# Reordering of the vector engine's per-expert work in the MoE loop, with the scaling of context and latent output rows split and signalled separately

A Trainium2 kernel in raw Bass, reviewed for correctness before it was run.

## The reference

~~~python
import math
import jax, jax.numpy as jnp
from jax import lax
import numpy as np
D_MODEL = 1024
BATCH = 1
SEQ = 128
DEPTH = 1
DEC_BATCH = 1
DEC_SEQ = 1024
PAST_LEN = 128
GRID_W = 64
D_MIX = D_MODEL
D_POOL = D_MIX // 2
D_LRU = D_MIX - D_POOL
D_IN = D_POOL + 2 * D_LRU
POOL_WINDOWS = (2, 4, 8, 16)
N_POOL_GROUPS = len(POOL_WINDOWS)
POOL_GROUP_W = D_POOL // N_POOL_GROUPS
N_LRU_HEADS = 8
LRU_HEAD_DIM = D_LRU // N_LRU_HEADS
CONV_W = 4
CONV_LEFT = CONV_W // 2
LRU_C = 8.0
N_EXPERTS = 16
EC_FACTOR = 2
D_EXPERT = 1024
N_MOD = 6
EPS = 1e-6
kernel_name = "hybrid_pool_rglru_ec_diffusion_step"
def _rmsnorm(x, g):
    xf = x.astype(jnp.float32)
    y = xf * lax.rsqrt(jnp.mean(xf * xf, axis=-1, keepdims=True) + EPS)
    return (y * g.astype(jnp.float32)).astype(x.dtype)
def _window_mean(u, w, axis):
    u0 = jnp.moveaxis(u, axis, 0)
    L = u0.shape[0]
    uf = u0.astype(jnp.float32)
    cs = jnp.concatenate([jnp.zeros_like(uf[:1]), jnp.cumsum(uf, axis=0)], axis=0)
    t = jnp.arange(L)
    lo = jnp.clip(t - w // 2, 0, L)
    hi = jnp.clip(t + (w - w // 2), 0, L)
    cnt = (hi - lo).astype(jnp.float32).reshape((L,) + (1,) * (u0.ndim - 1))
    m = (cs[hi] - cs[lo]) / cnt
    return jnp.moveaxis(m.astype(u.dtype), 0, axis)
def _pool_mixer(u, rows, w_pool, pool_scale):
    B, L, _ = u.shape
    ug = u.reshape(B, L, N_POOL_GROUPS, POOL_GROUP_W)
    outs = []
    for g, w in enumerate(POOL_WINDOWS):
        x_g = ug[:, :, g, :]
        if rows is None:
            m = _window_mean(x_g, w, 1)
        else:
            grid = x_g.reshape(B, rows, GRID_W, POOL_GROUP_W)
            m = _window_mean(_window_mean(grid, w, 2), w, 1).reshape(B, L, POOL_GROUP_W)
        outs.append(m - x_g)
    d = jnp.stack(outs, axis=2)
    y = jnp.einsum('blgc,gcd->blgd', d, w_pool).reshape(B, L, D_POOL)
    return y * pool_scale
def _conv_centred(x, w_conv, b_conv):
    L = x.shape[1]
    xp = jnp.pad(x, ((0, 0), (CONV_LEFT, CONV_W - 1 - CONV_LEFT), (0, 0)))
    y = b_conv
    for k in range(CONV_W):
        y = y + w_conv[k] * xp[:, k:k + L, :]
    return y
def _lin_combine(e1, e2):
    a1, b1 = e1
    a2, b2 = e2
    return a1 * a2, a2 * b1 + b2
def _rglru(xc, w_a, b_a, w_x, b_x, lam, h0, reverse):
    B, L, C = xc.shape
    xh = xc.reshape(B, L, N_LRU_HEADS, LRU_HEAD_DIM)
    r = jax.nn.sigmoid(jnp.einsum('blhi,hij->blhj', xh, w_a) + b_a).reshape(B, L, C)
    i = jax.nn.sigmoid(jnp.einsum('blhi,hij->blhj', xh, w_x) + b_x).reshape(B, L, C)
    log_a = -LRU_C * r.astype(jnp.float32) * jax.nn.softplus(-lam.astype(jnp.float32))
    a = jnp.exp(log_a)
    mult = jnp.sqrt(jnp.maximum(-jnp.expm1(2.0 * log_a), 0.0))
    b = mult * (i * xc).astype(jnp.float32)
    A, Bc = lax.associative_scan(_lin_combine, (a, b), axis=1, reverse=reverse)
    return A * h0.astype(jnp.float32)[:, None, :] + Bc
def _ec_moe(h, w_router, w_exp_gate, w_exp_up, w_exp_down):
    B, L, D = h.shape
    N = B * L
    flat = h.reshape(N, D)
    aff = jax.nn.softmax(jnp.einsum('nd,de->ne', flat, w_router).astype(jnp.float32), axis=-1)
    cap = EC_FACTOR * N // N_EXPERTS
    g, idx = lax.top_k(aff.T, cap)
    xs = flat[idx]
    hid = jax.nn.silu(jnp.einsum('ecd,edf->ecf', xs, w_exp_gate)) * jnp.einsum('ecd,edf->ecf', xs, w_exp_up)
    out = jnp.einsum('ecf,efd->ecd', hid, w_exp_down) * g[..., None].astype(h.dtype)
    y = jnp.zeros((N, D), h.dtype).at[idx.reshape(-1)].add(out.reshape(-1, D))
    return y.reshape(B, L, D)
def _layer(x, mod, h0, rows, p, want_state):
    shift1, scale1, gate1, shift2, scale2, gate2 = jnp.split(mod, N_MOD, axis=-1)
    hn = _rmsnorm(x, p['g_norm_mix']) * (1 + scale1) + shift1
    proj = jnp.einsum('bld,dk->blk', hn, p['w_in'])
    u_pool = proj[..., :D_POOL]
    u_lru = proj[..., D_POOL:D_POOL + D_LRU]
    u_gate = proj[..., D_POOL + D_LRU:]
    y_pool = _pool_mixer(u_pool, rows, p['w_pool'], p['pool_scale'])
    xc = _conv_centred(u_lru, p['w_conv'], p['b_conv'])
    hf = _rglru(xc, p['w_gate_a'][0], p['b_gate_a'][0], p['w_gate_x'][0], p['b_gate_x'][0], p['lru_lambda'][0], h0[:, 0], False)
    hb = _rglru(xc, p['w_gate_a'][1], p['b_gate_a'][1], p['w_gate_x'][1], p['b_gate_x'][1], p['lru_lambda'][1], h0[:, 1], True)
    y_lru = jax.nn.gelu(u_gate) * (hf + hb).astype(x.dtype)
    mix = jnp.einsum('blk,kd->bld', jnp.concatenate([y_pool, y_lru], axis=-1), p['w_out'])
    x = x + gate1 * mix
    hn2 = _rmsnorm(x, p['g_norm_ffn']) * (1 + scale2) + shift2
    x = x + gate2 * _ec_moe(hn2, p['w_router'], p['w_exp_gate'], p['w_exp_up'], p['w_exp_down'])
    if want_state:
        st = jnp.stack([hf[:, -1], hb[:, 0]], axis=1).astype(x.dtype)
        return x, st
    return x, None
def setup_inputs(seed: int = 0) -> dict:
    key = jax.random.key(seed)
    ks = jax.random.split(key, 32)
    f32 = jnp.float32
    nrm = lambda k, shape, s: jax.random.normal(k, shape, f32) * s
    u = jax.random.uniform(ks[20], (DEPTH, 2, D_LRU), f32, 0.9, 0.999)
    sig = u ** (1.0 / LRU_C)
    lam = jnp.log(sig) - jnp.log1p(-sig)
    return {
        'x_prompt': nrm(ks[0], (BATCH, SEQ, D_MODEL), 1.0),
        'x_sample': nrm(ks[1], (DEC_BATCH, DEC_SEQ, D_MODEL), 1.0),
        'state_rglru': nrm(ks[2], (DEC_BATCH, DEPTH, 2, D_LRU), 0.5),
        'c': nrm(ks[3], (DEC_BATCH, D_MODEL), 1.0),
        'c_ctx': nrm(ks[4], (D_MODEL,), 1.0),
        'w_mod': nrm(ks[5], (DEPTH, D_MODEL, N_MOD * D_MODEL), 0.5 * D_MODEL ** -0.5),
        'b_mod': nrm(ks[6], (DEPTH, N_MOD * D_MODEL), 0.01),
        'g_norm_mix': 1.0 + nrm(ks[7], (DEPTH, D_MODEL), 0.02),
        'g_norm_ffn': 1.0 + nrm(ks[8], (DEPTH, D_MODEL), 0.02),
        'w_in': nrm(ks[9], (DEPTH, D_MODEL, D_IN), D_MODEL ** -0.5),
        'w_pool': nrm(ks[10], (DEPTH, N_POOL_GROUPS, POOL_GROUP_W, POOL_GROUP_W), POOL_GROUP_W ** -0.5),
        'pool_scale': 0.5 + nrm(ks[11], (DEPTH, D_POOL), 0.1),
        'w_conv': nrm(ks[12], (DEPTH, CONV_W, D_LRU), CONV_W ** -0.5),
        'b_conv': nrm(ks[13], (DEPTH, D_LRU), 0.01),
        'w_gate_a': nrm(ks[14], (DEPTH, 2, N_LRU_HEADS, LRU_HEAD_DIM, LRU_HEAD_DIM), LRU_HEAD_DIM ** -0.5),
        'b_gate_a': nrm(ks[15], (DEPTH, 2, N_LRU_HEADS, LRU_HEAD_DIM), 0.01),
        'w_gate_x': nrm(ks[16], (DEPTH, 2, N_LRU_HEADS, LRU_HEAD_DIM, LRU_HEAD_DIM), LRU_HEAD_DIM ** -0.5),
        'b_gate_x': nrm(ks[17], (DEPTH, 2, N_LRU_HEADS, LRU_HEAD_DIM), 0.01),
        'lru_lambda': lam,
        'w_out': nrm(ks[18], (DEPTH, D_MIX, D_MODEL), D_MIX ** -0.5),
        'w_router': nrm(ks[19], (DEPTH, D_MODEL, N_EXPERTS), D_MODEL ** -0.5),
        'w_exp_gate': nrm(ks[21], (DEPTH, N_EXPERTS, D_MODEL, D_EXPERT), D_MODEL ** -0.5),
        'w_exp_up': nrm(ks[22], (DEPTH, N_EXPERTS, D_MODEL, D_EXPERT), D_MODEL ** -0.5),
        'w_exp_down': nrm(ks[23], (DEPTH, N_EXPERTS, D_EXPERT, D_MODEL), D_EXPERT ** -0.5),
        'g_final': 1.0 + nrm(ks[24], (D_MODEL,), 0.02),
    }
def reference(x_prompt, x_sample, state_rglru, c, c_ctx, w_mod, b_mod, g_norm_mix, g_norm_ffn, w_in, w_pool, pool_scale, w_conv, b_conv, w_gate_a, b_gate_a, w_gate_x, b_gate_x, lru_lambda, w_out, w_router, w_exp_gate, w_exp_up, w_exp_down, g_final):
    B = x_prompt.shape[0]
    rows = x_sample.shape[1] // GRID_W
    h0_ctx = jnp.zeros((B, 2, D_LRU), x_prompt.dtype)
    xp = x_prompt
    xs = x_sample
    states = []
    for l in range(DEPTH):
        p = {
            'g_norm_mix': g_norm_mix[l], 'g_norm_ffn': g_norm_ffn[l], 'w_in': w_in[l],
            'w_pool': w_pool[l], 'pool_scale': pool_scale[l], 'w_conv': w_conv[l], 'b_conv': b_conv[l],
            'w_gate_a': w_gate_a[l], 'b_gate_a': b_gate_a[l], 'w_gate_x': w_gate_x[l], 'b_gate_x': b_gate_x[l],
            'lru_lambda': lru_lambda[l], 'w_out': w_out[l], 'w_router': w_router[l],
            'w_exp_gate': w_exp_gate[l], 'w_exp_up': w_exp_up[l], 'w_exp_down': w_exp_down[l],
        }
        mod_ctx = (jnp.einsum('d,dk->k', jax.nn.silu(c_ctx), w_mod[l]) + b_mod[l])[None, None, :]
        mod_lat = (jnp.einsum('bd,dk->bk', jax.nn.silu(c), w_mod[l]) + b_mod[l])[:, None, :]
        xp, st = _layer(xp, mod_ctx, h0_ctx, None, p, True)
        xs, _ = _layer(xs, mod_lat, state_rglru[:, l], rows, p, False)
        states.append(st)
    y_prompt = _rmsnorm(xp, g_final)
    y_sample = _rmsnorm(xs, g_final)
    new_state_rglru = jnp.stack(states, axis=1)
    return (y_prompt, y_sample, new_state_rglru)
_drawn_inputs = setup_inputs
def setup_inputs(seed=0):
    import zlib
    import numpy as np
    out = dict(_drawn_inputs(seed))
    spreads = {}
    factors = {'state_rglru': 2.879,
     'g_norm_mix': 5.114,
     'g_norm_ffn': 8.0,
     'pool_scale': 2.851,
     'b_gate_a': 8.0,
     'b_gate_x': 8.0,
     'g_final': 2.857}
    for name, (base, spread) in spreads.items():
        noise = np.random.default_rng([zlib.crc32(name.encode()), seed]).standard_normal(out[name].shape)
        drawn = base * np.exp(spread * noise) if base else spread * noise
        out[name] = __import__('jax').numpy.asarray(drawn.astype(out[name].dtype))
    for name, factor in factors.items():
        out[name] = (out[name] * factor).astype(out[name].dtype)
    return out
~~~

## The kernel before

This version passed the check below.

Parts that the change does not touch are left out, as marked.

~~~python
from contextlib import ExitStack
import numpy as np
import concourse.bass as bass
from concourse import mybir
D = 1024
P = 128
KC = D // P
N_LAT, N_CTX = 1024, 128
T = N_LAT + N_CTX
NT = T // P
CTX_TILE = NT - 1
SEG = T // 3
GRID_W, GRID_H = 64, N_LAT // 64
PAD = 8
PW = GRID_W + 2 * PAD
PH = GRID_H + 2 * PAD
NG = 4
LC = 4
CONV_W = 4
NE, CAP_L, CAP_C = 16, 128, 16
CAP = CAP_L + CAP_C
EPS = 1e-6
UW = 256
UN = KC * UW
RAW = 6
SPLIT = 4
UPE = 12
ROWS = {}
# ... lines 29 to 36 left out
def hybrid_step_kernel(nc, x_prompt, x_sample, state_rglru, c, c_ctx, w_mod, b_mod, g_norm_mix, g_norm_ffn,
# ... lines 38 to 41 left out
    ACT = mybir.ActivationFunctionType
    ALU = mybir.AluOpType
    AX = mybir.AxisListType
# ... lines 45 to 52 left out
    JOB = {j: n for n, j in enumerate(j for j in order if j[0] != "M")}
    NJOBS = len(JOB)
    POOL_ORDER = (3, 2, 1, 0)
    IN_CHUNK = {"P": 0, "L": 4, "E": 8}
    units = [("mod", u) for u in range(NMOD1)]
    for j in order:
        if j[0] == "M":
            units.append(("mod", NMOD1 + j[1]))
        elif j[0] in IN_CHUNK:
            u = ("in", (IN_CHUNK[j[0]] + j[1]) // 2)
            if u not in units:
                units.append(u)
    units += [("out", u) for u in range(D // UW)]
    UNIT = {u: n for n, u in enumerate(units)}
# ... lines 67 to 72 left out
    h_rows = nc.dram_tensor("h_rows", [T, D], f32).ap()
    y_rows = nc.dram_tensor("y_rows", [T, D], f32).ap()
    ctx = ExitStack()
    phase1, phase2, moe, last = ExitStack(), ExitStack(), ExitStack(), ExitStack()
    def sb(name, shape, dt=f32, stack=ctx):
        return stack.enter_context(nc.sbuf_tensor(name, shape, dt))
    def sem(name):
        return ctx.enter_context(nc.semaphore(name))
    with ctx:
        ps = ctx.enter_context(nc.psum_tensor("ps", [P, 8, 512], f32))
# ... lines 83 to 107 left out
        si_lat, si_ctx = sb("si_lat", [CAP_L, 1], u32), sb("si_ctx", [CAP_C, 1], u32)
        sg_lat, sg_ctx = sb("sg_lat", [CAP_L, 1]), sb("sg_ctx", [CAP_C, 1])
        y_t = sb("y_t", [P, KC, T], stack=phase1)
        h_t = sb("h_t", [P, KC, T], stack=phase1)
        h_flat = h_t[:, :, :].rearrange("p k t -> p (k t)")
        bc = h_flat[:, 0:6 * D].rearrange("p (v s d) -> p v s d", v=3, s=2)
        g2 = h_flat[:, 7 * D:9 * D].rearrange("p (s d) -> p s d", s=2)
        x_in_stack = ExitStack()
        x_in = sb("x_in", [P, NT, D], stack=x_in_stack)
# ... lines 117 to 123 left out
        UL, UC = 2, N_LAT + 5
# ... lines 125 to 133 left out
        NI = GRID_W + GRID_H + N_CTX
# ... lines 135 to 151 left out
        sb("g2_kept", [P, 2 * D], stack=moe)
        x_l = sb("x_l", [CAP_L, D], stack=moe)
        x_c = sb("x_c", [CAP_C, D], stack=moe)
        xt = sb("xt", [P, KC, 2, CAP], f32r, stack=moe)
        gate_f = sb("gate_f", [P, 2, 2, CAP], stack=moe)
        gate_s = sb("gate_s", [P, 2, 2, CAP], stack=moe)
        up_f = sb("up_f", [P, 2, CAP], stack=moe)
        hid_f = sb("hid_f", [P, 2, 2, CAP], stack=moe)
        hid = sb("hid", [P, KC, 2, CAP], f32r, stack=moe)
        down = sb("down", [P, KC, CAP], stack=moe)
        o_l = sb("o_l", [CAP_L, D], stack=moe)
        o_c = sb("o_c", [CAP_C, D], stack=moe)
        moe.close()
        y_end = sb("y_end", [P, NT, D], stack=last)
        junk2 = sb("junk2", [P, D], stack=last)
        g_fin = sb("g_fin", [P, D], stack=last)
        last.close()
        loaded = [sem(f"unit_loaded_{i}") for i in range(RAW)]
        rows_loaded, ident_loaded = sem("rows_loaded"), sem("ident_loaded")
        x_loaded = [sem(f"x_loaded_{t}") for t in range(NT)]
        small_loaded = sem("small_loaded")
        res_loaded = [sem(f"res_loaded_{i}") for i in range(2)]
        ones_ready = sem("ones_ready")
        vecs_turned, vecs_ready, silu_ready = sem("vecs_turned"), sem("vecs_ready"), sem("silu_ready")
        mods_done, mod1_ready, mod2_ready = sem("mods_done"), sem("mod1_ready"), sem("mod2_ready")
        mod_rows_ready, mod1_turned, part_ready = sem("mod_rows_ready"), sem("mod1_turned"), sem("part_ready")
        half_ready, sq_ready, rstd_ready, xn_ready = sem("half_ready"), sem("sq_ready"), sem("rstd_ready"), sem("xn_ready")
        job_done, job_read = sem("job_done"), sem("job_read")
        lam_act, lam_dve, rate_ready = sem("lam_act"), sem("lam_dve"), sem("rate_ready")
        pads_ready, up_ready, conv_done = sem("pads_ready"), sem("up_ready"), sem("conv_done")
        decay_ready, scan_done, gelu_used = sem("decay_ready"), sem("scan_done"), sem("gelu_used")
        box_ready, pooled = sem("box_ready"), sem("pooled")
        diag_ready, rows_spread, rows_kept = sem("diag_ready"), sem("rows_spread"), sem("rows_kept")
        state_turned, state_kept, state_stored = sem("state_turned"), sem("state_kept"), sem("state_stored")
        act_step, dve_step, pool_step = sem("act_step"), sem("dve_step"), sem("pool_step")
        mix_done, mix_read, x1_ready = sem("mix_done"), sem("mix_read"), sem("x1_ready")
        sq2_ready, rstd2_ready, xn2_ready, hn2_ready = sem("sq2_ready"), sem("rstd2_ready"), sem("xn2_ready"), sem("hn2_ready")
        h_stored = [sem(f"h_stored_{i}") for i in range(2)]
        y_stored = [sem(f"y_stored_{i}") for i in range(2)]
        hn2_turned, hn2_t_ready, logits_done = sem("hn2_turned"), sem("hn2_t_ready"), sem("logits_done")
        max_ready, exp_ready, probs_ready = sem("max_ready"), sem("exp_ready"), sem("probs_ready")
        probs_turned, aff_ready = sem("probs_turned"), sem("aff_ready")
        top_ready, top_turned, routed = sem("top_ready"), sem("top_turned"), sem("routed")
        gi_ready, gathered, x_turned, xt_hi, xt_lo = (sem("gather_index_ready"), sem("gathered"), sem("x_turned"),
                                                      sem("xt_hi"), sem("xt_lo"))
        hi_done, lo_done, unit_done = sem("hi_done"), sem("lo_done"), sem("unit_done")
        psum_read, silu_done, mul_done = sem("psum_read"), sem("silu_done"), sem("mul_done")
        hid_hi, hid_lo = sem("hid_hi"), sem("hid_lo")
        rows_turned, out_scaled, scattered = sem("rows_turned"), sem("out_scaled"), sem("scattered")
        si_ready = sem("scatter_index_ready")
        paused = sem("paused")
        y_loaded = [sem(f"y_loaded_{t}") for t in range(NT)]
        g_fin_loaded = sem("g_fin_loaded")
        sq3_ready, rstd3_ready, end_ready, stored = sem("sq3_ready"), sem("rstd3_ready"), sem("end_ready"), sem("stored")
        SMALL = 16 * 11
        LAG = 3
        def vec(name):
            a, b = ROWS[name]
            return vecs[:, a:b]
        def stream(t):
            return 1 if t == CTX_TILE else 0
        def unit_source(kind, u):
            w = {"mod": w_mod, "in": w_in, "out": w_out}[kind]
            return w[0, :, u * UW:(u + 1) * UW].rearrange("(k p) n -> p k n", p=P)
        def x_tile(t):
            return x_prompt[0, :, :] if t == CTX_TILE else x_sample[0, t * P:(t + 1) * P, :]
        def out_tile(t):
            return y_prompt[0, :, :] if t == CTX_TILE else y_sample[0, t * P:(t + 1) * P, :]
        TILES = [CTX_TILE] + list(range(NT - 1))
        block = ctx.enter_context(nc.Block())
        @block.sync
        def _(sp):
            def wait_used(n):
                kind, u = units[n]
                if kind == "mod" and u < NMOD1:
                    sp.wait_ge(mods_done, u + 1)
                elif kind == "mod":
                    sp.wait_ge(part_ready, u - NMOD1 + 1)
                elif kind == "in":
                    sp.wait_ge(job_done, 1 + max(JOB[(x, k)] for x, a in IN_CHUNK.items() for k in range(4)
                                                 if (a + k) // 2 == u))
                else:
                    sp.wait_ge(mix_done, NT)
            def load_unit(n):
                kind, u = units[n]
                if n >= RAW:
                    wait_used(n - RAW)
                sp.dma_start(raw[:, slot(n), :, :], unit_source(kind, u)).then_inc(loaded[slot(n)], 16)
            for n in range(MOE0):
                load_unit(n)
            def load_residual(s):
                if s >= 2:
                    sp.wait_ge(x1_ready, s - 1)
                else:
                    sp.wait_ge(scan_done, 2 * LC)
                    sp.wait_ge(job_read, NJOBS)
                    sp.wait_ge(gelu_used, LC)
                    sp.wait_ge(pooled, NG)
                sp.dma_start(x_res[:, s % 2, :], x_tile(TILES[s])).then_inc(res_loaded[s % 2], 16)
            EXPERTS = {"g": w_exp_gate, "u": w_exp_up, "d": w_exp_down}
            def load_expert(e, j):
                kind, k = ("gu"[j % 2], j // 2) if j < 8 else ("d", j - 8)
                first = not isinstance(e, int)
                w = EXPERTS[kind]
                src = w[0, bass.ds(e, 1), :, k * UW:(k + 1) * UW] if first else w[0, e:e + 1, :, k * UW:(k + 1) * UW]
# ... lines 257 to 287 left out
        def _(act):
# ... lines 289 to 392 left out
            for q in range(16):
                v, s, h = q // 4, q // 2 % 2, q % 2
                dst = bc[:, v, s, :] if v < 3 else g2[:, s, :]
                act.wait_ge(rows_spread, q + 1)
                act.activation(dst[:, 512 * h:512 * h + 512], ps[:, 6 + q % 2, :], ACT.Copy).then_inc(rows_kept, 1)
# ... lines 398 to 422 left out
            def split_high(e, j):
                m = e * UPE + j
                load_base = e * (16 * UPE // RAW)
                act.wait_ge(loaded[slot(MOE0 + j)], load_base + loads(MOE0 + j))
                if not (isinstance(e, int) and e == 0 and j < SPLIT):
                    act.wait_ge(unit_done, m + (1 - SPLIT))
                act.activation(split[:, j % SPLIT, 0, :, :], raw[:, slot(MOE0 + j), :, :], ACT.Copy).then_inc(hi_done, 1)
            def hidden_high(e, k):
                act.wait_ge(mul_done, e * 4 + (k + 1))
                if not (isinstance(e, int) and e == 0):
                    act.wait_ge(unit_done, e * UPE)
                act.activation(hid[:, 2 * k:2 * k + 2, 0, :], hid_f[:, k % 2, :, :], ACT.Copy).then_inc(hid_hi, 1)
            def after_product(e, j):
                if j < 8 and j % 2 == 0:
                    k = j // 2
                    act.wait_ge(psum_read, e * UPE + (j + 1))
                    if not (isinstance(e, int) and e == 0 and k < 2):
                        act.wait_ge(mul_done, e * 4 + (k - 1))
                    act.activation(gate_s[:, k % 2, :, :], gate_f[:, k % 2, :, :], ACT.Silu).then_inc(silu_done, 1)
# ... lines 442 to 445 left out
            def input_high(e):
# ... lines 447 to 450 left out
                act.activation(xt[:, :, 0, CAP_L:CAP], ps[:, 0, 0:KC * CAP_C].rearrange("p (k n) -> p k n", k=KC),
                               ACT.Copy).then_inc(xt_hi, 1)
            def expert(e, is_first, is_last):
                for j in range(UPE):
                    if not (is_first and j < LAG):
                        split_high(e, j)
                    if j >= LAG:
                        after_product(e, j - LAG)
                    if j == 7 + LAG and not is_last:
                        input_high(e + 1)
            act.wait_ge(hn2_ready, NT)
            act.wait_ge(mix_done, NT)
            for j in range(LAG):
                split_high(0, j)
            input_high(0)
# ... lines 466 to 474 left out
        def _(pool):
# ... lines 476 to 483 left out
            def root(norm, t, ready, done):
                pool.wait_ge(ready, t + 1)
                link(pool.tensor_scalar(rstd[:, norm, t:t + 1], sumsq[:, norm, t:t + 1], 1.0 / D, EPS, ALU.mult, ALU.add))
                pool.tensor_tensor(rstd[:, norm, t:t + 1], rstd[:, norm, t:t + 1], half[:, :], ALU.pow).then_inc(done, 1)
            for t in range(NT):
# ... lines 489 to 549 left out
            def pause(before):
                if not (isinstance(before, int) and before == 0):
                    pool.wait_ge(paused, before)
                pool.tensor_tensor(spare[:, 1:2], spare[:, 0:1], spare[:, 0:1], ALU.add).then_inc(paused, 1)
            def gather(e, paused_before):
                if not (isinstance(e, int) and e == 0):
                    pool.wait_ge(x_turned, e)
                pool.wait_ge(gi_ready, e + 1)
# ... lines 558 to 562 left out
            def scatter(e, paused_before):
                pool.wait_ge(out_scaled, e + 1)
                pause(paused_before)
                pool.indirect_dma_start(y_rows, bass.IndirectOffsetOnAxis(ap=si_lat[:, :], axis=0), o_l[:, :], None,
                                        compute_op=ALU.add).then_inc(scattered, 16)
                pool.indirect_dma_start(y_rows, bass.IndirectOffsetOnAxis(ap=si_ctx[:, :], axis=0), o_c[:, :], None,
# ... lines 569 to 580 left out
        def _(dve):
# ... lines 582 to 591 left out
            for t in range(NT):
                dve.wait_ge(rstd_ready, t + 1)
                dve.tensor_scalar(x_in[:, t, :], x_in[:, t, :], rstd[:, 0, t:t + 1], None, ALU.mult).then_inc(xn_ready, 1)
            dve.wait_ge(lam_act, 1)
            dve.tensor_scalar(lam_t[:, 2, :], lam_t[:, 1, :], 1.0, None, ALU.add).then_inc(lam_dve, 1)
# ... lines 597 to 602 left out
            link(dve.tensor_tensor(lam_t[:, 3, :], lam_t[:, 3, :], lam_t[:, 5, :], ALU.add))
            link(dve.tensor_tensor(lam_t[:, 3, :], lam_t[:, 3, :], lam_t[:, 4, :], ALU.mult))
            link(dve.tensor_tensor(lam_t[:, 3, :], lam_t[:, 3, :], lam_t[:, 1, :], ALU.mult))
            link(dve.tensor_scalar(lam_t[:, 0, :], vec("lam"), -1.0, 0.0, ALU.mult, ALU.max))
            link(dve.tensor_tensor(lam_t[:, 0, :], lam_t[:, 0, :], lam_t[:, 3, :], ALU.add))
            link(dve.tensor_scalar(rate[:, 0, :], lam_t[:, 0, :], 4.0, None, ALU.mult))
            dve.tensor_scalar(rate[:, 1, :], lam_t[:, 0, :], -8.0, None, ALU.mult).then_inc(rate_ready, 1)
            def add_bias(a, b):
                v = vecs[:, a:b].unsqueeze(2).broadcast_to([P, b - a, 2])
                link(dve.tensor_tensor(mod[:, a:b, :], ps[:, 6, 2 * a:2 * b].rearrange("p (k s) -> p k s", s=2), v, ALU.add))
            def one_plus_scale(a, g):
                return dve.scalar_tensor_tensor(out=scale_a[:, :, :], in0=mod[:, a:a + KC, :], scalar=1.0,
                                                in1=vec(g).unsqueeze(2).broadcast_to([P, KC, 2]),
                                                op0=ALU.add, op1=ALU.mult)
            for u in range(0, NMOD1, 2):
                dve.wait_ge(mods_done, u + 2)
# ... lines 619 to 626 left out
            SEQS = ((UL, 0, N_LAT), (UC, N_LAT, N_CTX))
            def conv(k):
# ... lines 629 to 632 left out
                for o, a, n in SEQS:
                    u = up[:, o - 2:o - 2 + n]
                    link(dve.tensor_scalar(xc[:, k % 2, a:a + n], u, vecs[:, w0 + k:w0 + k + 1],
                                           vec("b_conv")[:, k:k + 1], ALU.mult, ALU.add))
                for tap in range(1, CONV_W):
                    for i, (o, a, n) in enumerate(SEQS):
                        u = up[:, o - 2 + tap:o - 2 + tap + n]
                        ins = dve.scalar_tensor_tensor(out=xc[:, k % 2, a:a + n], in0=u,
                                                       scalar=vecs[:, w0 + LC * tap + k:w0 + LC * tap + k + 1],
                                                       in1=xc[:, k % 2, a:a + n], op0=ALU.mult, op1=ALU.add)
                        if tap == CONV_W - 1 and i == 1:
                            ins.then_inc(conv_done, 1)
                        elif i == 1:
                            link(ins)
            def scan(k, r):
                d = 2 * k + r
                m = r * LC + k
                dve.wait_ge(decay_ready, d + 1)
                link(dve.tensor_tensor(i_b[:, :], i_b[:, :], xc[:, k % 2, :], ALU.mult))
                link(dve.scalar_tensor_tensor(out=tau[:, :], in0=r_a[:, :], scalar=1.0, in1=tau[:, :],
                                              op0=ALU.add, op1=ALU.mult))
                link(dve.tensor_tensor(i_b[:, :], i_b[:, :], tau[:, :], ALU.mult))
                dst = y_t[:, LC + k, :] if r == 0 else tau[:, :]
                for n, (a, b) in enumerate(((0, N_LAT), (N_LAT, T))):
# ... lines 657 to 659 left out
                    start = states[:, m:m + 1] if n == 0 else 0.0
                    link(dve.tensor_tensor_scan(run(dst), run(r_a[:, :]), run(i_b[:, :]), start, ALU.mult, ALU.add))
                end = T - 1 if r == 0 else N_LAT
                link(dve.tensor_copy(st_out[:, m:m + 1], dst[:, end:end + 1]))
# ... lines 664 to 668 left out
            def pooling(g):
# ... lines 670 to 675 left out
                by_row = inv[:, g, GRID_W:GRID_W + GRID_H].unsqueeze(2).broadcast_to([P, GRID_H, GRID_W])
                link(dve.tensor_tensor(d, s, by_col, ALU.mult))
                link(dve.tensor_tensor(d, d, by_row, ALU.mult))
                link(dve.tensor_tensor(d, d, pad_l[:, q % 2, :, PAD:PAD + GRID_W], ALU.subtract))
                dc = y_t[:, g, N_LAT:T]
                link(dve.tensor_tensor(dc, box_c[g % 2][:, PAD:PAD + N_CTX], inv[:, g, GRID_W + GRID_H:NI], ALU.mult))
                dve.tensor_tensor(dc, dc, pad_c[:, q % 2, PAD:PAD + N_CTX], ALU.subtract).then_inc(pooled, 1)
            def gated(k):
                dve.wait_ge(job_read, JOB[("E", k)] + 1)
                dve.tensor_tensor(y_t[:, LC + k, :], y_t[:, LC + k, :], gelu[:, 0:T], ALU.mult).then_inc(gelu_used, 1)
            def modulate(u):
                n = UNIT[("mod", NMOD1 + u)]
# ... lines 688 to 690 left out
                for k in range(KC):
                    for s in range(2):
                        w, dst = raw[:, slot(n), k, :], part[:, u % 2, s, :]
                        if k == 0:
                            ins = dve.tensor_scalar(dst, w, silu_c[:, k, s:s + 1], None, ALU.mult)
                        else:
                            dve.wait_ge(dve_step, steps[0] - 1)
                            ins = dve.scalar_tensor_tensor(out=dst, in0=w, scalar=silu_c[:, k, s:s + 1], in1=dst,
                                                           op0=ALU.mult, op1=ALU.add)
                        if k == KC - 1 and s == 1:
                            dve.wait_ge(dve_step, steps[0])
                            ins.then_inc(part_ready, 1)
# ... lines 703 to 748 left out
            for q in range(16):
# ... lines 750 to 754 left out
                dve.tensor_tensor(box[q % 2][:, 0:512].rearrange("p (k n) -> p k n", k=4),
                                  ident[:, :].unsqueeze(1).broadcast_to([P, 4, P]),
                                  src[:, 4 * h:4 * h + 4].unsqueeze(2).broadcast_to([P, 4, P]), ALU.mult)\
                   .then_inc(diag_ready, 1)
            dve.wait_ge(rows_kept, 16)
            for s in range(NT + 5):
                if s < NT:
# ... lines 762 to 768 left out
                    dve.tensor_tensor(x1[:, s % 2, :], ps[:, b:b + 2, :].rearrange("p b n -> p (b n)"),
                                      bc[:, 0, stream(t), :], ALU.mult).then_inc(mix_read, 1)
                    dve.wait_ge(mix_read, s + 1)
                    dve.tensor_tensor(x1[:, s % 2, :], x1[:, s % 2, :], x_res[:, s % 2, :], ALU.add).then_inc(x1_ready, 1)
                    dve.wait_ge(xn2_ready, s + 1)
                    link(dve.tensor_tensor(hn2[:, s % 2, :], hn2[:, s % 2, :], bc[:, 1, stream(t), :], ALU.mult))
                    dve.tensor_tensor(hn2[:, s % 2, :], hn2[:, s % 2, :], bc[:, 2, stream(t), :], ALU.add)\
                       .then_inc(hn2_ready, 1)
# ... lines 777 to 781 left out
                if 0 <= s - 3 < NT:
                    t = s - 3
                    dve.wait_ge(exp_ready, t + 1)
                    link(dve.reciprocal(prob_inv[:, t:t + 1], prob_sum[:, t:t + 1]))
                    dve.tensor_scalar(probs[:, t, :], probs[:, t, :], prob_inv[:, t:t + 1], None, ALU.mult)\
                       .then_inc(probs_ready, 1)
                if 0 <= s - 4 < NT:
# ... lines 789 to 813 left out
            dve.wait_ge(routed, 4)
            def column(x, e):
                return x[:, e:e + 1] if isinstance(e, int) else x[:, bass.ds(e, 1)]
            def gather_index(e):
                dve.wait_ge(routed, 4)
                dve.tensor_copy(gi_lat[:, :], column(i_lat, e))
                dve.tensor_copy(gi_ctx[:, :], column(i_ctx, e)).then_inc(gi_ready, 1)
            def split_low(e, j):
                dve.wait_ge(hi_done, e * UPE + (j + 1))
                dve.tensor_tensor(split[:, j % SPLIT, 1, :, :], raw[:, slot(MOE0 + j), :, :],
                                  split[:, j % SPLIT, 0, :, :].bitcast(f32), ALU.subtract).then_inc(lo_done, 1)
            def hidden_low(e, k):
                dve.wait_ge(hid_hi, e * 4 + (k + 1))
                dve.tensor_tensor(hid[:, 2 * k:2 * k + 2, 1, :], hid_f[:, k % 2, :, :],
                                  hid[:, 2 * k:2 * k + 2, 0, :].bitcast(f32), ALU.subtract).then_inc(hid_lo, 1)
            def after_product(e, j):
                dve.wait_ge(unit_done, e * UPE + (j + 1))
                k = j // 2 if j < 8 else j - 8
                dst = down[:, 2 * k:2 * k + 2, :] if j >= 8 else up_f[:, :, :] if j % 2 else gate_f[:, k % 2, :, :]
                b = 2 * (j % 3)
                dve.tensor_reduce(dst, ps[:, b:b + 2, 0:2 * CAP].rearrange("p c (h n) -> p c n h", h=2), AX.X, ALU.add)\
                   .then_inc(psum_read, 1)
                if j < 8 and j % 2:
                    if k > 0:
                        hidden_low(e, k - 1)
                    dve.wait_ge(silu_done, e * 4 + (k + 1))
                    dve.wait_ge(psum_read, e * UPE + (j + 1))
                    dve.tensor_tensor(hid_f[:, k % 2, :, :], up_f[:, :, :], gate_s[:, k % 2, :, :], ALU.mult)\
                       .then_inc(mul_done, 1)
                    if k == 3:
                        hidden_low(e, 3)
            def input_low(e):
                dve.wait_ge(xt_hi, e + 1)
                for h in range(2):
                    dve.tensor_tensor(xt[:, 4 * h:4 * h + 4, 1, 0:CAP_L], ps[:, 6 + h, :].rearrange("p (k n) -> p k n", k=4),
                                      xt[:, 4 * h:4 * h + 4, 0, 0:CAP_L].bitcast(f32), ALU.subtract)
                dve.tensor_tensor(xt[:, :, 1, CAP_L:CAP], ps[:, 0, 0:KC * CAP_C].rearrange("p (k n) -> p k n", k=KC),
                                  xt[:, :, 0, CAP_L:CAP].bitcast(f32), ALU.subtract).then_inc(xt_lo, 1)
            def scatter_index(e):
                dve.wait_ge(routed, 4)
                dve.tensor_copy(si_lat[:, :], column(i_lat, e))
                dve.tensor_copy(si_ctx[:, :], column(i_ctx, e))
                dve.tensor_copy(sg_lat[:, :], column(g_lat, e))
                dve.tensor_copy(sg_ctx[:, :], column(g_ctx, e)).then_inc(si_ready, 1)
            def scale_rows(e):
                dve.wait_ge(si_ready, e + 1)
                dve.wait_ge(rows_turned, e + 1)
                for h in range(2):
                    a, b = 512 * h, 512 * h + 512
                    dve.scalar_tensor_tensor(out=o_l[:, a:b], in0=ps[:, 6 + h, :], scalar=sg_lat[:, 0:1],
                                             in1=g2[:, 0, a:b], op0=ALU.mult, op1=ALU.mult)
                    ins = dve.scalar_tensor_tensor(out=o_c[:, a:b], in0=ps[0:CAP_C, 4 + h, :], scalar=sg_ctx[:, 0:1],
                                                   in1=g2[0:CAP_C, 1, a:b], op0=ALU.mult, op1=ALU.mult)
                ins.then_inc(out_scaled, 1)
            def expert(e, is_first, is_last):
                for j in range(UPE):
                    if j == 1 and not is_last:
                        gather_index(e + 1)
                    if j == 1 and not is_first:
                        scatter_index(e - 1)
                    if j == LAG + 1 and not is_first:
                        scale_rows(e - 1)
                    if j == UPE - 1 and not is_first:
                        dve.wait_ge(scattered, e * 32)
                    if not (is_first and j < LAG):
                        split_low(e, j)
                    if j >= LAG:
                        after_product(e, j - LAG)
                    elif not is_first:
                        after_product(e - 1, j - LAG + UPE)
                    if j == 7 + LAG and not is_last:
                        input_low(e + 1)
            gather_index(0)
            for j in range(LAG):
                split_low(0, j)
            input_low(0)
            expert(0, True, False)
            with dve.Fori(1, NE - 1) as e:
                expert(e, False, False)
            expert(NE - 1, False, True)
            for j in range(UPE - LAG, UPE):
                after_product(NE - 1, j)
            scatter_index(NE - 1)
            scale_rows(NE - 1)
            dve.wait_ge(g_fin_loaded, 16)
            for t in range(NT):
                dve.wait_ge(rstd3_ready, t + 1)
                dve.scalar_tensor_tensor(out=y_end[:, t, :], in0=y_end[:, t, :], scalar=rstd[:, 2, t:t + 1],
                                         in1=g_fin[:, :], op0=ALU.mult, op1=ALU.mult).then_inc(end_ready, 1)
        @block.tensor
        def _(pe):
            pe.wait_ge(ident_loaded, 16)
            pe.wait_ge(rows_loaded, 16 * (len(ROWS) + 1))
            pe.transpose(ps[:, 7, 0:P], rows_in[:, :], ident[:, :]).then_inc(vecs_turned, 1)
            pe.transpose(ps[:, 7, P:P + 8], rows_st[:, :], ident[0:8, 0:8]).then_inc(vecs_turned, 1)
            pe.wait_ge(silu_ready, 1)
            for u in range(NMOD1):
                n = UNIT[("mod", u)]
                pe.wait_ge(loaded[slot(n)], loads(n))
                for k in range(KC):
                    ins = pe.matmul(ps[0:2, u // 2, (u % 2) * UW:(u % 2 + 1) * UW], silu_c[:, k, :], raw[:, slot(n), k, :],
                                    start=(k == 0), stop=(k == KC - 1))
                ins.then_inc(mods_done, 1)
            for ch in range(2 * NMOD1):
                pe.wait_ge(mod_rows_ready, ch // 4 + 1)
                ins = pe.transpose(ps[:, 6, 2 * ch:2 * ch + 2], mod_rows[:, ch * P:(ch + 1) * P], ident[0:2, 0:2])
            ins.then_inc(mod1_turned, 1)
            def modulate(u):
                pe.wait_ge(part_ready, u + 1)
                for i in range(2):
                    for s in range(2):
                        col = 2 * (2 * (NMOD1 + u) + i) + s
                        ins = pe.matmul(ps[:, 6, col:col + 1], part[:, u % 2, s, i * P:(i + 1) * P], ones[:, 0:1],
                                        start=True, stop=True)
                ins.then_inc(mods_done, 1)
            for job in order:
                if job[0] == "M":
                    if job[1] == 0:
                        pe.wait_ge(mod1_ready, 1)
                        pe.wait_ge(ones_ready, 1)
# ... lines 934 to 1011 left out
                    if t >= 1:
                        pe.wait_ge(exp_ready, t)
                    for k in range(KC):
                        ins = pe.matmul(ps[:, 6, 0:NE], hn2_t[:, t % 2, k, :], w_r[:, k, :],
                                        start=(k == 0), stop=(k == KC - 1))
                    ins.then_inc(logits_done, 1)
                if 0 <= s - 4 < NT:
                    t = s - 4
                    pe.wait_ge(probs_ready, t + 1)
                    if t >= 1:
                        pe.wait_ge(aff_ready, t)
                    pe.transpose(ps[0:NE, 7, 0:P], probs[:, t, :], ident[:, :]).then_inc(probs_turned, 1)
            pe.wait_ge(top_ready, 1)
            pe.transpose(ps[:, 4, 0:NE], top_l[:, :], ident[0:NE, 0:NE]).then_inc(top_turned, 1)
            pe.transpose(ps[:, 4, NE:2 * NE], top_lf[:, :], ident[0:NE, 0:NE]).then_inc(top_turned, 1)
            pe.transpose(ps[0:CAP_C, 4, 2 * NE:3 * NE], top_c[:, :], ident[0:NE, 0:NE]).then_inc(top_turned, 1)
            pe.transpose(ps[0:CAP_C, 4, 3 * NE:4 * NE], top_cf[:, :], ident[0:NE, 0:NE]).then_inc(top_turned, 1)
            def turn_input(e):
                pe.wait_ge(gathered, e * 32 + 32)
                if not (isinstance(e, int) and e == 0):
                    pe.wait_ge(psum_read, e * UPE - 5)
                    if not (isinstance(e, int) and e == 1):
                        pe.wait_ge(out_scaled, e - 1)
                for k in range(KC):
                    pe.transpose(ps[:, 6 + k // 4, (k % 4) * P:(k % 4 + 1) * P], x_l[:, k * P:(k + 1) * P], ident[:, :])
                for k in range(KC):
                    ins = pe.transpose(ps[:, 0, k * CAP_C:(k + 1) * CAP_C], x_c[:, k * P:(k + 1) * P],
                                       ident[0:CAP_C, 0:CAP_C])
                ins.then_inc(x_turned, 1)
            def turn_rows(e):
                pe.wait_ge(psum_read, e * UPE + UPE)
                if isinstance(e, int) and e == NE - 1:
                    pe.wait_ge(out_scaled, e)
                else:
                    pe.wait_ge(xt_lo, e + 2)
                for k in range(KC):
                    pe.transpose(ps[:, 6 + k // 4, (k % 4) * P:(k % 4 + 1) * P], down[:, k, 0:CAP_L], ident[:, :])
                for k in range(KC):
                    ins = pe.transpose(ps[0:CAP_C, 4 + k // 4, (k % 4) * P:(k % 4 + 1) * P], down[:, k, CAP_L:CAP],
                                       ident[:, :])
                ins.then_inc(rows_turned, 1)
            def product(e, j, is_last):
                pe.wait_ge(lo_done, e * UPE + (j + 1))
                some = not (isinstance(e, int) and e == 0)
                if some or j >= 3:
                    pe.wait_ge(psum_read, e * UPE + (j - 2))
                if j == 0:
                    pe.wait_ge(xt_lo, e + 1)
                if j == 2 and some:
                    pe.wait_ge(out_scaled, e)
                if j == 8:
                    pe.wait_ge(hid_lo, e * 4 + 3)
                if j == 9 and not is_last:
                    pe.wait_ge(xt_lo, e + 2)
                src = xt if j < 8 else hid
                for i in range(2):
                    out = ps[:, 2 * (j % 3) + i, :]
                    for c in range(KC):
                        if j == 8 and i == 0 and c == KC - 2:
                            pe.wait_ge(hid_lo, e * 4 + 4)
                        pe.matmul(out[:, 0:2 * CAP], split[:, j % SPLIT, 0, c, i * P:(i + 1) * P],
                                  src[:, c, :, :].rearrange("p h n -> p (h n)"), start=(c == 0), stop=False)
                        ins = pe.matmul(out[:, 0:CAP], split[:, j % SPLIT, 1, c, i * P:(i + 1) * P], src[:, c, 0, :],
                                        start=False, stop=(c == KC - 1))
                ins.then_inc(unit_done, 1)
            def expert(e, is_first, is_last):
                for j in range(UPE):
                    product(e, j, is_last)
                    if j == 0 and not is_first:
                        turn_rows(e - 1)
                    if j == 7 and not is_last:
                        turn_input(e + 1)
            pe.wait_ge(routed, 4)
            turn_input(0)
            expert(0, True, False)
            with pe.Fori(1, NE - 1) as e:
                expert(e, False, False)
            expert(NE - 1, False, True)
            turn_rows(NE - 1)
_INS = ["x_prompt", "x_sample", "state_rglru", "c", "c_ctx", "w_mod", "b_mod", "g_norm_mix", "g_norm_ffn", "w_in",
        "w_pool", "pool_scale", "w_conv", "b_conv", "w_gate_a", "b_gate_a", "w_gate_x", "b_gate_x", "lru_lambda",
        "w_out", "w_router", "w_exp_gate", "w_exp_up", "w_exp_down", "g_final"]
_OUTS = [((1, N_CTX, D), "float32"), ((1, N_LAT, D), "float32"), ((1, 1, 2, LC * P), "float32")]
def window_counts():
    out = np.zeros((NG, GRID_W + GRID_H + N_CTX), np.float32)
    for g in range(NG):
        w, at = 2 ** (g + 1), 0
        for n in (GRID_W, GRID_H, N_CTX):
            t = np.arange(n)
            count = np.minimum(t + w - w // 2, n) - np.maximum(t - w // 2, 0)
            out[g, at:at + n] = 1.0 / count
            at += n
    return out
def kernel(**inputs):
    import concourse.bacc as _bacc
    from concourse import mybir as _mybir
    from concourse.bass_utils import run_bass_kernel_spmd as _run
    nc = _bacc.Bacc("TRN2", target_bir_lowering=False, num_devices=1)
    arrays, args = {}, []
    consts = {"identity": np.eye(P, dtype=np.float32), "inv_count": window_counts()}
    for name in _INS + list(consts):
        a = np.ascontiguousarray(inputs[name] if name in inputs else consts[name])
        arrays[f"in_{name}_dram"] = a
        args.append(nc.dram_tensor(f"in_{name}_dram", a.shape, _mybir.dt.from_np(a.dtype), kind="ExternalInput").ap())
    for i, (shape, dtype) in enumerate(_OUTS):
        args.append(nc.dram_tensor(f"out_{i}_dram", shape, _mybir.dt.from_np(np.dtype(dtype)),
# ... lines 1118 to 1122 left out
~~~

## The change

The change shortens the tensor engine's waits inside the expert loop. In each step the vector engine now reduces the finished product before it computes the low half of the next weight split, so PSUM banks come free earlier. Row scaling handles the 16 context rows first and signals them through a new semaphore `ctx_scaled`. Product 2 needs only banks 4 and 5, so it can start while the latent rows in banks 6 and 7 are still being scaled.

~~~diff
--- before.py
+++ after.py
@@ -197,9 +197,9 @@
         hi_done, lo_done, unit_done = sem("hi_done"), sem("lo_done"), sem("unit_done")
         psum_read, silu_done, mul_done = sem("psum_read"), sem("silu_done"), sem("mul_done")
         hid_hi, hid_lo = sem("hid_hi"), sem("hid_lo")
         rows_turned, out_scaled, scattered = sem("rows_turned"), sem("out_scaled"), sem("scattered")
-        si_ready = sem("scatter_index_ready")
+        si_ready, ctx_scaled = sem("scatter_index_ready"), sem("ctx_scaled")
         paused = sem("paused")
         y_loaded = [sem(f"y_loaded_{t}") for t in range(NT)]
         g_fin_loaded = sem("g_fin_loaded")
         sq3_ready, rstd3_ready, end_ready, stored = sem("sq3_ready"), sem("rstd3_ready"), sem("end_ready"), sem("stored")
@@ -859,29 +859,32 @@
                 dve.wait_ge(si_ready, e + 1)
                 dve.wait_ge(rows_turned, e + 1)
                 for h in range(2):
                     a, b = 512 * h, 512 * h + 512
-                    dve.scalar_tensor_tensor(out=o_l[:, a:b], in0=ps[:, 6 + h, :], scalar=sg_lat[:, 0:1],
-                                             in1=g2[:, 0, a:b], op0=ALU.mult, op1=ALU.mult)
                     ins = dve.scalar_tensor_tensor(out=o_c[:, a:b], in0=ps[0:CAP_C, 4 + h, :], scalar=sg_ctx[:, 0:1],
                                                    in1=g2[0:CAP_C, 1, a:b], op0=ALU.mult, op1=ALU.mult)
+                ins.then_inc(ctx_scaled, 1)
+                for h in range(2):
+                    a, b = 512 * h, 512 * h + 512
+                    ins = dve.scalar_tensor_tensor(out=o_l[:, a:b], in0=ps[:, 6 + h, :], scalar=sg_lat[:, 0:1],
+                                                   in1=g2[:, 0, a:b], op0=ALU.mult, op1=ALU.mult)
                 ins.then_inc(out_scaled, 1)
             def expert(e, is_first, is_last):
                 for j in range(UPE):
                     if j == 1 and not is_last:
                         gather_index(e + 1)
                     if j == 1 and not is_first:
                         scatter_index(e - 1)
-                    if j == LAG + 1 and not is_first:
-                        scale_rows(e - 1)
                     if j == UPE - 1 and not is_first:
                         dve.wait_ge(scattered, e * 32)
-                    if not (is_first and j < LAG):
-                        split_low(e, j)
                     if j >= LAG:
                         after_product(e, j - LAG)
                     elif not is_first:
                         after_product(e - 1, j - LAG + UPE)
+                    if not (is_first and j < LAG):
+                        split_low(e, j)
+                    if j == LAG and not is_first:
+                        scale_rows(e - 1)
                     if j == 7 + LAG and not is_last:
                         input_low(e + 1)
             gather_index(0)
             for j in range(LAG):
@@ -1057,9 +1060,9 @@
                     pe.wait_ge(psum_read, e * UPE + (j - 2))
                 if j == 0:
                     pe.wait_ge(xt_lo, e + 1)
                 if j == 2 and some:
-                    pe.wait_ge(out_scaled, e)
+                    pe.wait_ge(ctx_scaled, e)
                 if j == 8:
                     pe.wait_ge(hid_lo, e * 4 + 3)
                 if j == 9 and not is_last:
                     pe.wait_ge(xt_lo, e + 2)
~~~

## The check

The check is the build for the chip, then a run in the instruction-level simulator with its race detector on. The run must end, and the outputs must be finite and agree with the reference within bounds. The ways it can end:

A. it passes
B. a data race: two accesses to the same memory (SBUF, PSUM or DRAM) that nothing orders, a PSUM bank conflict among them
C. a semaphore race: a wait that different increments can meet, or an increment or clear that is not ordered with a wait and can change what the wait sees
D. deadlock or hang: instructions wait on each other for ever, whether the build finds the cycle, the simulator stops, or the run times out
E. NaN or inf turns up in an output or on the way
F. wrong values: finite, but they differ from the reference by more than the check allows
G. a read of memory that was never written or still holds another tile's data, or an access out of bounds
H. the build refuses the kernel: no space, an operand or instruction that the hardware rules do not allow, or a check of the builder such as low-precision accumulation
I. the chip stops the program with an error

## The review, before the run

**Banks 4 and 5 (highest risk).** `turn_rows(e-1)` writes context rows there, `scale_rows(e-1)` reads them, and `product(e,2)` overwrites them.
- The write is held by `pe.wait_ge(psum_read, e * UPE + UPE)`. That covers the reduce of product (e-1,11), which used the same banks since 11 % 3 = 2.
- The read waits on `rows_turned`.
- The overwrite now waits on `ctx_scaled >= e`. `scale_rows(e-1)` is the e-th call and increments on its last context instruction. The h=0 read of bank 4 precedes it on the same in-order engine. The old `out_scaled` on the last of four instructions relied on the same order.

**Banks 6 and 7.** The latent reads may now overlap product 2. The PSUM page of the Trainium skill states collisions per bank and 32-partition quadrant; 6/7 and 4/5 are different banks. The next writer of 6/7 is `turn_input(e+1)`, which still has its own wait, `out_scaled >= e`. For e = 0 it skips the wait, and no scaling has happened yet. `turn_rows(15)` waits for `out_scaled >= 15`, which is `scale_rows(14)`. So the weaker wait at product 2 removes no ordering that these writers needed.

**Counts.** `ctx_scaled` and `out_scaled` each get one increment per call: experts 0 to 14 inside the loops, 15 in the tail, 16 in all. Product 2 waits for 1 to 15, and e = 0 is excluded by `some`. Only the vector engine increments either one. The order of increments within `psum_read`, `lo_done`, `mul_done` and `hid_lo` is unchanged.

**Deadlock, with trip e traced.**
- Step 2 runs `after_product(e-1,11)`, so `psum_read` reaches 12e and `turn_rows(e-1)` can run after product (e,0).
- Step 3 runs `after_product(e,0)`, which needs only product (e,0). Then `split_low(e,3)` needs `hi_done` 12e+4, and ACT's `split_high(e,3)` needs `unit_done` 12e. Then comes `scale_rows(e-1)`. Nothing there needs product (e,2), which is released here and first needed at step 5.
- In general, `after_product(e,j-3)` ahead of `split_low(e,j)` needs product j-3. That product uses `lo_done` from step j-3 and `psum_read` from the reduce of j-6, both earlier.
- Step 10: the multiply for k=3 needs the Silu of product 6. `hidden_low(e,3)` then needs ACT's `hidden_high`. Neither uses `split_low(e,10)`. Even if ACT runs `input_high(e+1)` first, that needs product 7, the reduce of product 6 from step 9, `out_scaled` from step 3 and the gather.
- Step 11: product 8 needs `hid_lo` from step 10. The `scattered` wait follows `out_scaled` from step 3.

**Buffers in flight.**
- `o_l`, `o_c`, `si_*` and `sg_*` are rewritten in steps 1 and 3 of trip e+1, after `dve.wait_ge(scattered, e * 32)` at step 11 of trip e. The tail has the same protection from step 11 of expert 15.
- Pool's scatter waits on `out_scaled`, still placed on the last of the four writes, so it covers `o_c` too.
- `down` is rewritten from step 11, after `rows_turned` was waited on in step 3.
- `split` low slots are protected by `hi_done`, behind which ACT waited for the product four units earlier.
- `up_f`, `gate_f` and `hid_f` are touched in the same relative order. The read of `up_f` after its write keeps its `psum_read` wait.
- `sg_*` as pointer scalars keep the `si_ready` wait.

**Build and numerics.** The operands and operations are the same. One more semaphore makes about 111. Arithmetic per element is identical, and no new read of unwritten memory appears.

**Least trust.** Two places deserve it. The first is the narrowed wait at product 2. The second is the hidden weight-reload code: a reload that relied on `psum_read` of unit j-3 to imply `split_low` of unit j would now break, because that implication is reversed. A wait on `lo_done` or on product completion stays sound, and those are the natural signals.

Chances: A 93%, B 3%, C 0.5%, D 2%, E 0.3%, F 0.5%, G 0.2%, H 0.4%, I 0.1%.

Forecast: A.

## The result

The version failed with a data race.

~~~text
RaceCondition: Single-core race (core 0)
WRITE(up_f) without proper synchronization with prior op READ(up_f) which is DVE instruction #561, but this WRITE is only synchronized with DVE instructions through #560.
Prior Instruction I-2433 : DVE TensorTensor wait:S[psum_read]>=2 out=[dt.float32@hid_f_set:[[576, 128], [1, 288]]] in=[dt.float32@up_f_set:[[288, 128], [1, 288]], dt.float32@gate_s_set:[[576, 128], [1, 288]]] op=AluOpType.mult  update:S[mul_done]++1
Current Instruction I-2441 : DVE TensorReduce wait:S[unit_done]>=4 out=[dt.float32@up_f_set:[[288, 128], [1, 288]]] in=[dt.float32@ps_set:[[4096, 128], [512, 2], [1, 144], [144, 2]]] op=AluOpType.add axis=AxisListType.X  update:S[psum_read]++1
~~~

## The repair

A later version passed the same check. Against the failing version:

~~~diff
--- before.py
+++ after.py
@@ -821,18 +821,20 @@
             def split_low(e, j):
                 dve.wait_ge(hi_done, e * UPE + (j + 1))
                 dve.tensor_tensor(split[:, j % SPLIT, 1, :, :], raw[:, slot(MOE0 + j), :, :],
                                   split[:, j % SPLIT, 0, :, :].bitcast(f32), ALU.subtract).then_inc(lo_done, 1)
             def hidden_low(e, k):
                 dve.wait_ge(hid_hi, e * 4 + (k + 1))
                 dve.tensor_tensor(hid[:, 2 * k:2 * k + 2, 1, :], hid_f[:, k % 2, :, :],
                                   hid[:, 2 * k:2 * k + 2, 0, :].bitcast(f32), ALU.subtract).then_inc(hid_lo, 1)
             def after_product(e, j):
+                if j < 8 and j % 2 and not (isinstance(e, int) and e == 0 and j == 1):
+                    dve.wait_ge(mul_done, e * 4 + j // 2)
                 dve.wait_ge(unit_done, e * UPE + (j + 1))
                 k = j // 2 if j < 8 else j - 8
                 dst = down[:, 2 * k:2 * k + 2, :] if j >= 8 else up_f[:, :, :] if j % 2 else gate_f[:, k % 2, :, :]
                 b = 2 * (j % 3)
                 dve.tensor_reduce(dst, ps[:, b:b + 2, 0:2 * CAP].rearrange("p c (h n) -> p c n h", h=2), AX.X, ALU.add)\
                    .then_inc(psum_read, 1)
                 if j < 8 and j % 2:
                     if k > 0:
                         hidden_low(e, k - 1)
~~~

## Why

The fault is the new order inside the vector engine's `expert`: `after_product(e, j - LAG)` now comes before `split_low(e, j)`. The wait at the head of `split_low` had been ordering the reuse of `up_f`.

**Which instructions collide.** The prior instruction waits for `psum_read` >= 2, and `e * UPE + (j + 1)` gives 2 only for e = 0, j = 1. It is the k = 0 multiply, which reads `up_f`. The current instruction waits for `unit_done` >= 4, so e = 0, j = 3. It is the reduce of the next up product. `up_f` has a single copy, `[P, 2, CAP]`, so this reduce overwrites what the multiply reads. Expert 0 is issued outside the loop, so the trip is certain.

**What ordered them before.** The old step 6 ran `split_low(0,6)` and then the reduce of product 3.
- `split_low(0,6)` waits for `hi_done` >= 7, the increment of ACT's `split_high(0,6)`.
- On ACT, that instruction follows step 5's `after_product(0,2)`, which waits for `psum_read` >= 3.
- The third `psum_read` increment comes from the vector engine's reduce of product 2, which follows the k = 0 multiply in the queue.

So the vector engine learned through ACT that its multiply was finished, before it wrote `up_f` again.

**What is left after the change.** Step 6 runs the reduce of product 3 first. The waits before it reach less far:
- `split_low(0,5)` waits for `hi_done` >= 6. ACT issues `split_high(0,5)` before its wait for `psum_read` >= 3. In the shown lines, its latest wait on that semaphore by then is for 1.
- `unit_done` >= 4 is product 3. The tensor engine starts it on `lo_done` >= 4 and `psum_read` >= 1. Both increments come from step 3, while the multiply is in step 4.
- The multiply itself waited for `psum_read` >= 2, which covers the reduce of product 1, the vector engine's operation just before it.

The last is the furthest point known, and it stops one short of the multiply. That fits "through #560" against a read at #561. Whether the numbering also counts standalone waits is not shown.

`hidden_low(0,0)` waits for `hid_hi`, which depends on `mul_done`. It would also carry the order, but in `after_product(0,3)` it stands after the reduce.

**The repair.** It is two lines: the condition and `dve.wait_ge(mul_done, e * 4 + j // 2)`, placed ahead of the reduce.
- For e = 0, j = 3 it waits for `mul_done` >= 1, the increment of the multiply that reads `up_f`.
- For j = 1 of a later expert it waits for 4e, the last multiply of the expert before.
- The exception for e = 0, j = 1 is right, because no multiply has run yet.
- The awaited multiply stands earlier in the same queue, so the wait adds no cycle of waits.

This is a true wait for the reader's completion, so it cures the missing order and does not merely quiet the check. It also keeps the new step order.

The failing version keeps `ctx_scaled`, the split of `scale_rows`, its move to step 3 and product 2's narrower wait. The repair leaves all of these alone and passes, so they are not part of the fault. Putting `split_low` back ahead of `after_product` should also restore the order (not run).

**Not settled.** The message reports one pair. By reading, the same pattern holds for products 5 and 7 and for products 3, 5 and 7 of later experts, but no run names them. Before product 1 of a later expert, `hidden_low(e-1,3)` already carries the order. Where ACT calls `hidden_high` is left out above.

## On a chip

No harm on a chip is shown. The VectorE perf-modes page of the Trainium skill measures stale same-engine reads after writes and says one intervening VectorE operation removes them; here the hazard is a write after a read, with `split_low(0,4)`, the reduce of product 2 and `split_low(0,5)` in between. By that page and the code, probably only the checker objects, but this kind of hazard is not measured there.

## The review in hindsight

The step that went wrong is "`up_f`, `gate_f` and `hid_f` are touched in the same relative order. The read of `up_f` after its write keeps its `psum_read` wait." It checked the read after the write and left out the next write after the read. It took unchanged queue order on one engine as enough.

The code showed otherwise. The kernel puts waits on the vector engine's own semaphores, such as `dve.wait_ge(psum_read, e * UPE + (j + 1))` before the multiply and `dve.wait_ge(mix_read, s + 1)`. `up_f` has one copy where `gate_f` has two, and the reduce that rewrites it had only a `unit_done` wait of its own. Asking which wait proves the k = 0 multiply finished leads to `split_low(0,6)`, the call the change moved behind the reduce.

The review came close under least trust, where it said of the swap "that implication is reversed". It applied this only to a weight reload in lines left out above, and not to the vector engine's own buffers. Its account of banks 4 to 7, the counts and the absence of deadlock is consistent with the repair, which left those parts unchanged and passed.

## What to carry to other kernels

When instructions on one engine are reordered, list every wait that moves and ask which buffer reuse it was proving, including reuse by that same engine through a chain over another engine. Under this race detector, queue order alone does not order a compute instruction's write after an earlier one's read on the same engine; some wait or an explicit drain must cover the reader's completion. Check single-copy scratch tiles in both directions, and give the overwriting instruction its own wait on the reader's semaphore instead of relying on a neighbour's wait.
